# A change to a kernel

A Trainium2 kernel in raw Bass for eight cores. Each change is traced through the code before it is run; then its result is given, and at the end why.

## The inputs

From the reference program:

~~~python
D_MODEL = 1024
BATCH = 8
SEQ = 2048
DEPTH = 2
N_A_LAYERS = DEPTH // 2
N_B_LAYERS = DEPTH - N_A_LAYERS
D_FF = 2816
LRU_WIDTH = D_MODEL
LRU_BLOCKS = 4
LRU_BLOCK_WIDTH = LRU_WIDTH // LRU_BLOCKS
CONV_WIDTH = 4
RG_C = 8.0
N_HEADS = 8
QK_DIM = 64
V_DIM = 2 * QK_DIM
KV_WIDTH = N_HEADS * (2 * QK_DIM + V_DIM)
ROPE_THETA = 10000.0
Q_BLOCK = 128
EPS = 1e-6
kernel_name = "yoco_hawk_diffattn_macaron"
def setup_inputs(seed: int = 0) -> dict:
    key = jax.random.key(seed)
    ks = jax.random.split(key, 32)
    f32 = jnp.float32
    nrm = lambda k, shape, fan_in: jax.random.normal(k, shape, f32) * (fan_in ** -0.5)
    gain = lambda k, shape: 1.0 + 0.02 * jax.random.normal(k, shape, f32)
    small = lambda k, shape: 0.01 * jax.random.normal(k, shape, f32)
    R = LRU_WIDTH
    u = jax.random.uniform(ks[14], (N_A_LAYERS, R), f32, 0.9, 0.999)
    a0 = u ** (1.0 / RG_C)
    rg_lambda = jnp.log(a0) - jnp.log1p(-a0)
    return {
        "x": jax.random.normal(ks[0], (BATCH, SEQ, D_MODEL), f32),
        "ffn1_norm": gain(ks[1], (DEPTH, D_MODEL)),
        "ffn1_w_in": nrm(ks[2], (DEPTH, D_MODEL, 2 * D_FF), D_MODEL),
        "ffn1_w_out": nrm(ks[3], (DEPTH, D_FF, D_MODEL), D_FF),
        "mix_norm": gain(ks[4], (DEPTH, D_MODEL)),
        "ffn2_norm": gain(ks[5], (DEPTH, D_MODEL)),
        "ffn2_w_in": nrm(ks[6], (DEPTH, D_MODEL, 2 * D_FF), D_MODEL),
        "ffn2_w_out": nrm(ks[7], (DEPTH, D_FF, D_MODEL), D_FF),
        "rg_w_in": nrm(ks[8], (N_A_LAYERS, D_MODEL, 2 * R), D_MODEL),
        "rg_b_in": small(ks[9], (N_A_LAYERS, 2 * R)),
        "rg_conv_w": nrm(ks[10], (N_A_LAYERS, CONV_WIDTH, R), CONV_WIDTH),
        "rg_conv_b": small(ks[11], (N_A_LAYERS, R)),
        "rg_gate_w": nrm(ks[12], (N_A_LAYERS, LRU_BLOCKS, LRU_BLOCK_WIDTH, 2 * LRU_BLOCK_WIDTH), LRU_BLOCK_WIDTH),
        "rg_gate_b": small(ks[13], (N_A_LAYERS, LRU_BLOCKS, 2 * LRU_BLOCK_WIDTH)),
        "rg_lambda": rg_lambda,
        "rg_w_out": nrm(ks[15], (N_A_LAYERS, R, D_MODEL), R),
        "rg_b_out": small(ks[16], (N_A_LAYERS, D_MODEL)),
        "kv_norm": gain(ks[17], (D_MODEL,)),
        "w_kv": nrm(ks[18], (D_MODEL, KV_WIDTH), D_MODEL),
        "diff_w_q": nrm(ks[19], (N_B_LAYERS, D_MODEL, N_HEADS * 2 * QK_DIM), D_MODEL),
        "diff_lambda": 0.1 * jax.random.normal(ks[20], (N_B_LAYERS, 4, QK_DIM), f32),
        "diff_subln": gain(ks[21], (N_B_LAYERS, V_DIM)),
        "diff_w_o": nrm(ks[22], (N_B_LAYERS, N_HEADS * V_DIM, D_MODEL), N_HEADS * V_DIM),
        "final_norm": gain(ks[23], (D_MODEL,)),
    }
~~~

## The kernel

This version passes the check below. Parts that the changes do not touch are left out, as marked.

~~~python
import math
from contextlib import ExitStack
import numpy as np
import ml_dtypes
import concourse.bass as bass
import concourse.mybir as mybir
from concourse.bass_utils import run_bass_kernel_spmd
F32 = mybir.dt.float32
BF16 = mybir.dt.bfloat16
AF = mybir.ActivationFunctionType
ALU = mybir.AluOpType
AX = mybir.AxisListType
T = 2048
D = 1024
KD = 8
FF = 2816
NFF = 22
NB = 512
NTB = 4
EPS = 1e-6
# ... lines 21 to 38 left out
FGROUPS = [[0, 1, 2, 3], [4, 5, 6, 7, 8], [9, 10, 11, 12, 13], [14, 15, 16, 17], [18, 19, 20, 21]]
# ... lines 40 to 42 left out
GAINS = [("ffn1_norm0",), ("mix_norm0",), ("ffn2_norm0",), ("ffn1_norm1",), ("mix_norm1",),
         ("ffn2_norm1",), ("final_norm",)]
class Count:
    def __init__(self, sem, step=1):
        self.sem = sem
        self.step = step
        self.n = 0
        self.at = {}
    def up(self, name):
        self.n += self.step
        self.at[name] = self.n
        return self.sem, self.step
# ... lines 55 to 57 left out
class Queue:
    def __init__(self, eng, counting):
        self.eng = eng
        self.counting = counting
        self.seen = {}
        self.held = None
    def wait_ge(self, count, name):
        if self.counting:
            return
        v = count.at[name]
        if self.seen.get(count, 0) >= v:
            return
        self.seen[count] = v
        if self.held is not None:
            self.eng.wait_ge(*self.held)
        self.held = (count.sem, v)
    def go(self, ins):
        if self.held is not None:
            ins._wait_ge(*self.held)
            self.held = None
        return ins
    def end(self):
        if self.held is not None:
            self.eng.wait_ge(*self.held)
# ... lines 82 to 160 stand in the diff
                yield "ca", 0, 0
# ... lines 162 to 176 stand in the diff
    yield "xe", 0, 3, 6
    yield "ca", 0, 2
# ... lines 179 to 185 left out
    for i in range(NHALF):
        j = i + 1
        more = j < NHALF
        tb = i // 2 - 1
# ... lines 190 to 218 left out
        yield "gb", i, 3, last
        yield "ge", i, 3, last
# ... lines 221 to 232 stand in the diff
        yield "ex", i, 0
        if more:
# ... lines 235 to 265 left out
        if out:
            yield "oe", tb, 6, 7
            yield "oe", tb, 7, 6
# ... lines 269 to 278 stand in the diff
            yield "xm", j + 1, 0, 0
            yield "xm", j + 1, 1, 1
# ... lines 281 to 286 left out
            if i % 2:
                yield "gb", j, 1, 7
# ... lines 289 to 296 stand in the diff
    out = []
    for kind, which in kinds:
# ... lines 299 to 305 left out
class Filler:
    def __init__(self, units, banks):
        self.units = list(units)
        self.banks = banks
        self.now = None
        self.n = 0
        self.credit = 0.0
        self.between = []
# ... lines 314 to 345 left out
    def flush(self):
        for st in self.emit(1e9):
            yield st
        self.credit = 0.0
def kv_order():
    yield ("rope",)
# ... lines 352 to 366 stand in the diff
    for st in f.flush():
        yield st
    yield ("ones1",)
    todo = []
# ... lines 371 to 375 left out
    for i in range(n):
# ... lines 377 to 386 left out
                    yield st
            yield "s", i + 1
# ... lines 389 to 396 stand in the diff
        if p == 3 and (hd, qb, kt) == (0, 2, 0):
            for m in FGROUPS[0]:
# ... lines 399 to 402 left out
        for due, st in [t for t in todo if t[0] <= i]:
# ... lines 404 to 407 left out
        todo = [t for t in todo if t[0] > i]
# ... lines 409 to 413 left out
    for due, st in todo:
# ... lines 415 to 417 left out
            yield st
    held, f.between = f.between, []
# ... lines 420 to 427 stand in the diff
    for st in late:
        yield st
    for st in f.flush():
        yield st
BLOCKS = []
# ... lines 433 to 440 left out
def build_program():
    nc = bass.Bass("TRN2", target_bir_lowering=False)
    def dram_in(name, shape, dt=F32):
        return nc.dram_tensor(name, list(shape), dt, kind="ExternalInput").ap()
    xT = dram_in("xT", [D, T])
    cvec_d = dram_in("cvec", [128, NCV])
# ... lines 447 to 453 stand in the diff
    rg_w_out = dram_in("rg_w_out", [1, D, D])
    w_pair = {k: dram_in(n, [4, 128, KD, 256]) for k, n in (("Q", "wq_pairs"), ("K", "wk_pairs"), ("V", "wv_pairs"))}
# ... lines 456 to 458 left out
    with ExitStack() as es:
        es.enter_context(nc.allow_low_precision("bf16 matmul operands, fp32 accumulation"))
        def region(name, nbytes):
            return es.enter_context(nc.sbuf_tensor(name, [128, nbytes // 4], F32))[:]
# ... lines 463 to 480 left out
        def PS(i, a=0, b=NB):
            return PSUM[:, i * NB + a:i * NB + b]
        def cv(name, c=0, n=1):
            return CVB[:, CV[name] + c:CV[name] + c + n]
# ... lines 485 to 490 stand in the diff
        HT2 = view(R1, 0, F32, (KD, T))
        XN0 = view(R1, 0, BF16, (KD, T))
        XN2 = view(R0, 0, BF16, (KD, T))
        XC = view(R1, 32768, BF16, (KD, T))
# ... lines 495 to 500 left out
        def root(k, tb):
            return ROOT3[tb] if k == 3 else ROOT5[tb % 2] if k == 5 else RSTD[tb % 2]
        G = view(R2, 0, BF16, (5, T))
        WIN_A = [view(R2, 20480 + i * 4096, BF16, (2, KD, 128)) for i in range(4)]
        WIN_B = [view(R1, 32768 + i * 4096, BF16, (2, KD, 128)) for i in range(4)]
        WIN_OF = [WIN_A, WIN_B, WIN_A, WIN_A]
        WOUT = [view(R2, 36864 + i * 2048, BF16, (D,)) for i in range(10)]
        OUTS = [view(R0, 32768 + i * 16384, F32, (KD, NB)) for i in range(2)]
# ... lines 509 to 520 left out
        XST = [view(R2, 16384 + i * 1024, BF16, (NB,)) for i in range(4)]
        WP = {"Q": view(R2, 20480, BF16, (KD, 256)), "K": view(R2, 24576, BF16, (KD, 256)),
              "V": view(R2, 28672, BF16, (KD, 256))}
        VVB = [view(R2, 32768, BF16, (16, 2, 130)), view(R0, 32768, BF16, (16, 2, 130))]
        KTB = [view(R2, 41088, BF16, (2, T)), view(R0, 41088, BF16, (2, T))]
        QTB = [view(R2, 49280, BF16, (2, T)), view(R0, 49280, BF16, (2, T))]
        PT = [view(R2, 57472 + i * 2048, BF16, (2, NB)) for i in range(3)]
        TT4 = [view(R2, 63616 + i * 2048, F32, (NB,)) for i in range(5)]
        DLAM = view(R2, 71808, F32, (256,))
        OP = view(R2, 73856, F32, (4, 128))
        SQF = view(R0, 57472, F32, (4, 128))
        OSB = view(R0, 59520, F32, (8, 129))
        ONB = [view(R0, 63680, BF16, (4, 128)), view(R2, 75904, BF16, (4, 128))]
        OT = view(R0, 0, BF16, (8, T))
        WO = view(R2, 0, BF16, (KD, D))
        WOF = [view(R2, 20480 + i * 4096, F32, (D,)) for i in range(2)]
# ... lines 537 to 543 stand in the diff
        wri_v = rg_w_in[0].rearrange("(kc p) n -> p kc n", p=128)
        counters = []
        def counter(name, step=1):
            counters.append(Count(es.enter_context(nc.semaphore(name)), step))
            return counters[-1]
        cvec_in, c16_in, rope_in, dlam_in = (counter(n, 16) for n in ("cvec_in", "c16_in", "rope_in", "dlam_in"))
        x_in = [counter("x_in%d" % i, 16) for i in range(NTB + 1)]
        win_in = [counter("win_in%d" % i, 16) for i in range(4)]
# ... lines 552 to 559 left out
        stored = [counter("stored%d" % i, 16) for i in range(2)]
        squared, summed, logged, rooted, normed = (counter(n) for n in ("squared", "summed", "logged", "rooted", "normed"))
        up, gated, mixed, down, added = (counter(n) for n in ("up", "gated", "mixed", "down", "added"))
        setup = counter("setup")
# ... lines 564 to 571 left out
        proj_ps, v_sb, turned, rot = (counter(n) for n in ("proj_ps", "v_sb", "turned", "rot"))
# ... lines 573 to 575 left out
        def walk():
            for name in STAGES:
# ... lines 578 to 585 left out
                        yield st
# ... lines 587 to 609 stand in the diff
                return q.go(e.matmul(out, lhsT, rhs, start=first, stop=final, skip_group_check=shared))
            def fill(bank, count, name):
                if emptied[bank]:
                    q.wait_ge(*emptied[bank])
                emptied[bank] = (count, name)
# ... lines 615 to 627 stand in the diff
                    WIN = WIN_OF[s]
                    XN = XN2 if s == 3 else XN0
# ... lines 630 to 659 stand in the diff
                    _, i, c, bank = st
# ... lines 661 to 663 left out
                    for kc in range(KD):
                        ins = matmul(PS(bank), WRB[:, kc, ch * 128:(ch + 1) * 128], XN0[:, kc, ts(i // 2)], kc == 0, kc == KD - 1)
                    ins.then_inc(*gate_ps.up((i, c)))
                elif what == "gt":
# ... lines 668 to 671 left out
                    for half in range(2):
                        bank = 2 + 2 * jj + half
                        fill(bank, acts if half else opened, ("r", i, c) if half else (i, c))
                        for kk in range(2):
                            lo = half * 256 + jj * 128
# ... lines 677 to 726 left out
                elif what == "pv":
# ... lines 728 to 741 left out
                    for t, mp in order:
# ... lines 743 to 749 left out
                        ins = matmul(PS(bank, (a % 3) * 129, (a % 3) * 129 + 129), PT[i % 3][:, mp, t * 128:(t + 1) * 128],
                                     VVB[p % 2][:, kt, hd, 0:129], opens, kt == 4 * qb + t, True)
                    ins.then_inc(*pv_ps.up(i))
                elif what == "turn":
# ... lines 754 to 756 left out
                    for t in range(4):
                        ins = q.go(e.transpose(PTR[bank][:, t, :], ONB[BLOCKS.index(b) % 2][:, t, :], IDENT))
                    ins.then_inc(*tr_ps.up(b))
            q.end()
        def scalar(e, counting):
            q = Queue(e, counting)
            pair = 0
            def act(out, in_, func, bias=0.0, scale=1.0):
# ... lines 765 to 806 stand in the diff
                    _, s, m, tb = st
# ... lines 808 to 810 left out
                    act(SG[pair], PS(2 * pair), AF.Silu).then_inc(*gated.up((s, m, tb)))
# ... lines 812 to 906 left out
        def vector(e, counting):
# ... lines 908 to 911 left out
            held = {}
# ... lines 913 to 917 left out
            def stt(out, in0, s, in1, op0, op1):
                return q.go(e.scalar_tensor_tensor(out, in0, s, in1, op0, op1))
            def tensor_tensor(out, in0, in1, op):
                return q.go(e.tensor_tensor(out, in0, in1, op))
            q.wait_ge(cvec_in, 0)
# ... lines 923 to 929 stand in the diff
                        q.wait_ge(up, ({1: 0, 3: 1, 4: 2}[k], NFF - 1, tb))
                    elif k == 2:
                        q.wait_ge(gate_ps, (2 * tb + 1, 3))
                    elif k == 5:
                        q.wait_ge(proj_ps, ("O", tb, KD - 1))
                    elif k == 6:
                        if tb == 0:
                            q.wait_ge(pv_ps, len(ASTEPS) - 1)
# ... lines 938 to 952 stand in the diff
                    j = FGROUPS[gi].index(m)
                    q.wait_ge(gated, (s, m, tb))
                    if gi:
                        q.wait_ge(down, (s, gi - 1, KD - 1, tb))
                        if s == 2 and gi == 1:
                            q.wait_ge(normed, (3, 3, "kv_norm", KD - 1))
                    elif s == 1:
                        if tb == 0:
                            if m < 2:
                                q.wait_ge(gates_ps, (NHALF - 1, 3))
                            else:
                                q.wait_ge(down, ("r", NTB - 1, KD - 1))
                    elif s and m == 0 and tb == 0:
                        q.wait_ge(down, (s - 1, len(FGROUPS) - 1, KD - 1, NTB - 1))
                        if s == 3:
                            q.wait_ge(proj_ps, ("O", 3, KD - 1))
                    if s == 3 and gi == 1:
                        q.wait_ge(summed, (5, 3, KD - 1))
# ... lines 971 to 985 stand in the diff
                    tensor_scalar(dv("hgb", 0, 16), cv("rg_gate_b", 0, 16), 0.5, None, ALU.mult)
                    q.go(e.memset(dv("hist", 0, 24), 0.0))
                    q.go(e.memset(dv("hst", 0, 8), 0.0)).then_inc(*setup.up(0))
# ... lines 989 to 1020 left out
                elif what == "oe":
                    _, tb, mo, bank = st
                    q.wait_ge(down, ("r", tb, mo))
                    stt(HT0[:, mo, ts(tb)], PS(bank), cv("rg_b_out", mo), HT0[:, mo, ts(tb)], ALU.add, ALU.add).then_inc(*added.up(("r", tb, mo)))
                elif what == "rope":
                    q.wait_ge(down, final_down(2, NTB - 1))
                    q.go(e.memset(VVB[0][:, :, :, 128:129], 1.0)).then_inc(*ones_set.up(0))
                elif what == "ones1":
                    for tb in range(NTB):
                        q.wait_ge(spilled[tb], 0)
                    q.go(e.memset(VVB[1][:, :, :, 128:129], 1.0)).then_inc(*ones_set.up(1))
                elif what == "lambda":
                    lp = TT4[0]
                    q.wait_ge(normed, (4, NTB - 1, "mix_norm1", KD - 1))
                    q.wait_ge(turned, ("K", 0, NTB - 1, 1))
                    q.wait_ge(dlam_in, 0)
                    tensor_tensor(lp[:, 0:64], DLAM[:, 0:64], DLAM[:, 64:128], ALU.mult)
                    tensor_tensor(lp[:, 64:128], DLAM[:, 128:192], DLAM[:, 192:256], ALU.mult).then_inc(*lam.up("products"))
                    q.wait_ge(lam, "products")
                    for i in range(2):
                        ins = q.go(e.tensor_reduce(dv("lam_s", i), lp[:, 64 * i:64 * i + 64], AX.X, ALU.add))
                    ins.then_inc(*lam.up("sums"))
# ... lines 1043 to 1047 left out
                elif what == "done":
                    _, unit, bank = st
                    if unit[0] == "O":
                        _, tb, mo = unit
# ... lines 1052 to 1054 left out
                    elif unit[0] != "V":
# ... lines 1056 to 1060 left out
                        q.wait_ge(proj_ps, unit)
                        if held.get("rot"):
                            q.wait_ge(rot, held["rot"])
                        if half == 0:
                            if unit == ("K", 0, 0, 0):
                                q.wait_ge(mixed, (2, NFF - 1, NTB - 1))
                                q.wait_ge(normed, (4, 1, "mix_norm1", KD - 1))
                            if unit == ("Q", 0, 0, 0):
                                q.wait_ge(lam, "sums")
                            tensor_tensor(ta, PS(bank), cosr, ALU.mult)
                            tensor_tensor(tc, PS(bank), sinr, ALU.mult).then_inc(*turned.up(unit))
                            held["half"] = (ta, tc)
                        else:
                            tensor_tensor(ta, PS(bank), sinr, ALU.mult)
                            tensor_tensor(tc, PS(bank), cosr, ALU.mult).then_inc(*turned.up(unit))
# ... lines 1076 to 1116 left out
                    tensor_tensor(SQF, OP, OP, ALU.mult).then_inc(*epi.up(("sq", b)))
# ... lines 1118 to 1135 left out
        def gpsimd(e, counting):
            q = Queue(e, counting)
            for st in walk():
                what = st[0]
                if what == "win":
# ... lines 1141 to 1143 left out
                    else:
                        if s == 1:
                            q.wait_ge(x_ps, (NHALF - 1, 3))
                        elif s == 3:
                            q.wait_ge(wo_sb, 7)
# ... lines 1149 to 1155 stand in the diff
                        q.wait_ge(down, (s, GROUP_OF[m - 10], KD - 1, NTB - 1))
                    elif s == 1 and m == 0:
                        q.wait_ge(down, ("r", NTB - 1, KD - 1))
                    elif s == 2 and m == 0:
                        q.wait_ge(down, final_down(1, NTB - 1))
# ... lines 1161 to 1209 left out
                elif what == "s":
# ... lines 1211 to 1213 left out
                    if j >= 0:
                        for mp in range(2):
                            c0 = 128 * j
                            q.wait_ge(probs, (i, mp))
                            q.go(e.tensor_tensor(PT[i % 3][:, mp, c0:c0 + 128], PT[i % 3][:, mp, c0:c0 + 128], TRI, ALU.mult)).then_inc(*masked.up((i, mp)))
            q.end()
        def sync(e, counting):
            q = Queue(e, counting)
            xx = 0
            q.go(e.dma_start(out=CVB, in_=cvec_d)).then_inc(*cvec_in.up(0))
            q.go(e.dma_start(out=C16, in_=c16_d.rearrange("p (a b) -> p a b", a=3))).then_inc(*c16_in.up(0))
# ... lines 1225 to 1242 stand in the diff
                    q.go(e.dma_start(out=ROPE, in_=rope_d.rearrange("p (a t) -> p a t", a=2))).then_inc(*rope_in.up(0))
                elif what == "done" and st[1][0] in "KQ" and st[1][3] == 1:
# ... lines 1245 to 1247 left out
                    dst = (KTB if kind == "K" else QTB)[p % 2]
# ... lines 1249 to 1254 left out
                    for hf in range(2):
                        for hm in range(4):
                            q0 = (hm % 2) * 64 + hf * 32
                            ins = q.go(e.dma_start(out=dst[q0:q0 + 32, hm // 2, ts(tb)], in_=XST[2 * x + hf][hm * 32:hm * 32 + 32, :]))
                            ins.then_inc(*rot_in[x].up((kind, p, tb)))
                            rot_in[x].at[(kind, p)] = rot_in[x].n
                elif what == "reload":
# ... lines 1262 to 1265 left out
                    q.wait_ge(proj_ps, ("K", 3, NTB - 1, 1))
                    q.go(e.dma_start(out=HT2[:, :, ts(tb)], in_=hs_d[tb])).then_inc(*reloaded[tb].up(0))
                elif what == "wo":
                    hh = st[1]
                    if hh >= 2:
                        q.wait_ge(wo_sb, hh - 2)
# ... lines 1272 to 1279 stand in the diff
        for c in counters:
            c.n = 0
# ... lines 1282 to 1298 left out
def _host_consts():
# ... lines 1300 to 1308 left out
    kk = np.arange(128)[:, None]
    qq = np.arange(128)[None, :]
    c16[:, 2, :] = (qq >= kk).astype(np.float32)
    return rope, c16.reshape(128, 384).astype(ml_dtypes.bfloat16)
# ... lines 1313 to 1318 stand in the diff
        vec = np.asarray(vec, dtype=np.float32).reshape(-1)
        n = vec.shape[0] // 128
# ... lines 1321 to 1334 left out
def run(inputs, cores=8, trace=False):
# ... lines 1336 to 1341 left out
    w_kv = np.asarray(inputs["w_kv"], dtype=np.float32).reshape(D, 8, 256)
    wv = np.ascontiguousarray(w_kv[:, :, 128:256]).reshape(KD, 128, 4, 256)
# ... lines 1344 to 1352 stand in the diff
        "rg_w_out": np.ascontiguousarray(inputs["rg_w_out"], dtype=np.float32),
        "wq_pairs": _pair_cols(inputs["diff_w_q"][0]),
# ... lines 1355 to 1370 left out
~~~

## The check

Each version is built for the chip and then run in the instruction-level simulator with its race detector on. The run must end, and the outputs must be finite and agree with the reference within bounds. A version can fail by a data race, a semaphore race, a deadlock, NaN or inf, wrong values, a read of memory that it has not written, or a refusal by the build. The simulator fills memory that was never written with NaN and refuses most reads of bytes that still belong to an earlier tile.

## Change 1, to the kernel above

~~~diff
--- before.py
+++ after.py
@@ -82,79 +82,151 @@
             self.held = None
 IN_NORM = {0: 0, 1: 2, 2: 3, 3: 5}
 OUT_NORM = {0: 1, 1: 3, 2: 4, 3: 6}
+LAST = len(FGROUPS) - 1
+HALVES = (4, 5)
+def width(tb):
+    return NB if tb < NTB else NB // 2
+def n2(k, tb, lo=0, hi=KD):
+    return [("n2", k, tb, c) for c in range(lo, hi)]
+def norm1(k, tb, bank=7):
+    for c in range(KD):
+        yield "sq", k, tb, c
+    for c in range(KD):
+        yield "nm", k, tb, c, bank
+    yield "rt", k, tb, bank
+def late_norm(k, tb, bank=7):
+    return [("nm", k, tb, c, bank) for c in range(5, KD)] + [("rt", k, tb, bank)]
+def laid(steps, side, kinds, each):
+    side = list(side)
+    for st in steps:
+        yield st
+        if st[0] in kinds:
+            for _ in range(each):
+                if side:
+                    yield side.pop(0)
+    for st in side:
+        yield st
+class Banks:
+    def __init__(self, banks):
+        self.banks = banks
+        self.n = 0
+    def next(self):
+        self.n += 1
+        return self.banks[self.n % len(self.banks)]
+def ffn_head(s):
+    k = IN_NORM[s]
+    first = FGROUPS[0]
+    if s == 0:
+        for st in norm1(0, 0):
+            yield st
+        for st in n2(0, 0):
+            yield st
+        yield "up", 0, first[0], 0
+        yield "up", 0, first[1], 0
+        for tb in range(1, NTB):
+            if tb > 1:
+                for m in first[:2]:
+                    yield "up", 0, m, tb - 1
+            for c in range(4):
+                yield "sq", 0, tb, c
+            yield "up", 0, first[2], tb - 1
+            for c in range(4):
+                yield "nm", 0, tb, c, 7
+            for c in range(4, KD):
+                yield "sq", 0, tb, c
+            yield "up", 0, first[3], tb - 1
+            for c in range(4, KD):
+                yield "nm", 0, tb, c, 7
+            yield "rt", 0, tb, 7
+            for st in n2(0, tb):
+                yield st
+        for m in first:
+            yield "up", 0, m, NTB - 1
+        return
+    units = [("up", s, m, tb) for tb in range(NTB) for m in first if (s, tb) != (1, 0) or m >= 2]
+    if s == 1:
+        side = late_norm(2, 3) + n2(2, 2) + n2(2, 3)
+    elif s == 2:
+        side = late_norm(3, 3) + n2(3, 3) + [("kv", tb, c) for tb in range(NTB) for c in range(KD)]
+    else:
+        side = n2(5, 2) + [("sq", 5, 3, c) for c in range(4)]
+        for c in range(4):
+            side += [("nm", 5, 3, c, 7), ("sq", 5, 3, c + 4)]
+        side += [("nm", 5, 3, c, 7) for c in range(4, KD)] + [("rt", 5, 3, 7)] + n2(5, 3)
+    for st in laid(units, side, ("up",), 3 if s < 3 else 5):
+        yield st
 def ffn_order(s):
-    k = IN_NORM[s]
     if s < 3:
         for m in FGROUPS[0] if s != 1 else ():
             yield "win", s, m
         for m in FGROUPS[0]:
             yield "wout", s, m
-    if s == 0:
-        for st in norm1(0, 0):
-            yield st
-        yield "n2", 0, 0
-        for st in norm1(0, 1):
-            yield st
-    for tb in range(NTB):
-        for m in FGROUPS[0]:
-            if (s, tb) != (1, 0) or m >= 2:
-                yield "up", s, m, tb
-        if s == 0:
-            if tb < 3:
-                yield "n2", 0, tb + 1
-            if tb < 2:
-                for st in norm1(0, tb + 2):
-                    yield st
-        elif tb == 0:
-            yield "n2", k, 2
-            for st in norm1(k, 3):
-                yield st
-        elif tb == 1:
-            yield "n2", k, 3
-        if s == 2 and tb:
-            for t in ((), (0,), (1, 2), (3,))[tb]:
-                yield "kv", t
+    for st in ffn_head(s):
+        yield st
+    banks = Banks([4, 5, 6])
     for m in (4, 5, 6):
         yield "win", s, m
-    for gi, grp in enumerate(FGROUPS):
-        final = gi == len(FGROUPS) - 1
+    for gi, grp in enumerate(FGROUPS[:LAST]):
         for m in grp if gi else ():
             if m + 3 < NFF:
                 yield "win", s, m + 3
-            for tb in range(NTB) if not final else ():
+            for tb in range(NTB):
                 yield "up", s, m, tb
-        if not final:
-            for m in FGROUPS[gi + 1]:
-                yield "wout", s, m
-            for mo in range(KD):
-                for tb in range(NTB):
-                    yield "down", s, gi, mo, tb
-            continue
-        if s == 0:
-            yield ("rg_weights",)
-        k = OUT_NORM[s]
-        for tb in range(NTB):
-            if tb:
-                yield "sq", k, tb - 1
-            yield "up", s, grp[0], tb
-            if (s, tb) == (0, 3):
-                yield "xm", 0, 0, 6
-            yield "up", s, grp[1], tb
-            if tb:
-                yield "n1", k, tb - 1, 7
-            if (s, tb) == (0, 1):
-                yield ("setup",)
-            if tb >= 2:
-                yield "n2", k, tb - 2
-            if (s, tb) == (0, 3):
+        for m in FGROUPS[gi + 1]:
+            yield "wout", s, m
+        for mo in range(KD):
+            for tb in range(NTB):
+                yield "down", s, gi, mo, tb, banks.next()
+    for st in ffn_end(s):
+        yield st
+def ffn_end(s):
+    k = OUT_NORM[s]
+    grp = FGROUPS[LAST]
+    banks = Banks([4, 5] if s == 0 else [4, 5, 6])
+    for m in grp:
+        if m + 3 < NFF:
+            yield "win", s, m + 3
+        yield "up", s, m, 0
+    if s == 0:
+        yield ("rg_weights",)
+        yield ("setup",)
+    for tb in range(NTB):
+        more = tb + 1 < NTB
+        if more:
+            yield "up", s, grp[0], tb + 1
+        if tb:
+            for st in n2(k, tb - 1, 3, 6):
+                yield st
+        if (s, tb) == (0, 2):
+            yield "xm", 0, 0, 6
+        if s == 3 and not more:
+            for st in closing():
+                yield st
+            return
+        for mo in range(KD):
+            yield "down", s, LAST, mo, tb, banks.next()
+            if tb and mo in (3, 6):
+                yield "n2", k, tb - 1, 6 + mo // 6
+            yield "sq", k, tb, mo
+            if mo >= 3:
+                yield "nm", k, tb, mo - 3, 7
+        if more:
+            yield "up", s, grp[1], tb + 1
+            yield "nm", k, tb, 5, 7
+            if (s, tb) == (0, 2):
                 yield "hi", 0, 0
                 yield "xe", 0, 0, 6
                 yield "cv", 0, 0
                 yield "hi", 0, 1
                 yield "xm", 0, 1, 6
-            for m in grp[2:]:
-                yield "up", s, m, tb
-            if (s, tb) == (0, 3):
+            yield "up", s, grp[2], tb + 1
+            yield "nm", k, tb, 6, 7
+            yield "nm", k, tb, 7, 7
+            yield "rt", k, tb, 7
+            yield "up", s, grp[3], tb + 1
+            for st in n2(k, tb, 0, 3):
+                yield st
+            if (s, tb) == (0, 2):
                 yield "xe", 0, 1, 6
                 yield "cv", 0, 1
                 yield "hi", 0, 2
@@ -162,15 +234,37 @@
                 yield "ca", 0, 1
                 yield "xm", 0, 2, 6
                 yield "xe", 0, 2, 6
-            for mo in range(KD):
-                yield "down", s, gi, mo, tb
-def norm1(k, tb, bank=7):
-    yield "sq", k, tb
-    yield "n1", k, tb, bank
+def closing():
+    a, b = HALVES
+    for mo in range(KD):
+        yield "down", 3, LAST, mo, a, 4 + mo % 2
+        if mo in (3, 6):
+            yield "n2", 6, NTB - 2, 6 + mo // 6
+        yield "sq", 6, a, mo
+        if mo >= 3:
+            yield "nm", 6, a, mo - 3, 7
+    for mo in range(KD):
+        yield "down", 3, LAST, mo, b, 4 + mo % 2
+        if mo < 3:
+            yield "nm", 6, a, mo + 5, 7
+        if mo == 2:
+            yield "rt", 6, a, 7
+        yield "sq", 6, b, mo
+        if mo >= 3:
+            yield "nm", 6, b, mo - 3, 6
+        if mo >= 4:
+            for st in n2(6, a, 2 * mo - 8, 2 * mo - 6):
+                yield st
+    for st in late_norm(6, b, 6):
+        yield st
+    for st in n2(6, b):
+        yield st
 NHALF = 2 * NTB
 def rg_order():
     yield "gt", 0, 0
     yield "gt", 0, 1
+    for st in late_norm(1, 3):
+        yield st
     yield "cv", 0, 2
     yield "hi", 0, 3
     yield "xm", 0, 3, 6
@@ -221,12 +315,9 @@
         if out:
             yield "om", tb, 0, 7
             yield "om", tb, 1, 6
-        if i == 0:
-            yield "n2", 1, 1
-        elif i in (1, 3):
-            yield "n2", 1, 2 + i // 2
-        elif i in (5, 7):
-            yield "n2", 2, i // 2 - 2
+        if i in (1, 5, 7):
+            for st in n2(1, 3) if i == 1 else n2(2, i // 2 - 2):
+                yield st
         if out:
             yield "oe", tb, 0, 7
             yield "om", tb, 2, 7
@@ -269,10 +360,7 @@
         if i == 6:
             for m in FGROUPS[0]:
                 yield "win", 1, m
-        if i == 1:
-            for st in norm1(1, 3):
-                yield st
-        elif i % 2:
+        if i % 2 and i > 1:
             for st in norm1(2, i // 2 - 1):
                 yield st
         if j + 1 < NHALF:
@@ -289,8 +377,11 @@
     yield "up", 1, 0, 0
     yield "up", 1, 1, 0
     for mo in range(KD):
-        yield "om", 3, mo, 6 + mo % 2
-        yield "oe", 3, mo, 6 + mo % 2
+        yield "om", 3, mo, 4 + mo % 3
+        yield "oe", 3, mo, 4 + mo % 3
+        yield "sq", 2, 3, mo
+        if mo >= 3:
+            yield "nm", 2, 3, mo - 3, 7
 ASTEPS = [(p, hd, qb, kt) for p in range(3) for hd in range(2) for qb in range(NTB) for kt in range(4 * qb + 4)]
 ASTEPS += [(3, hd, qb, kt) for qb in range(NTB) for hd in range(2) for kt in range(4 * qb + 4)]
 def proj_units(p, kinds):
@@ -352,15 +443,11 @@
     for kind in ("V", "K", "Q"):
         yield "w", kind, 0
     f = Filler(proj_units(0, [("V", range(12))])[:-1], [0, 1, 2, 3])
-    for st in f.flush():
-        yield st
-    yield "n2", 4, 2
-    for st in norm1(4, 3):
+    for st in laid(f.flush(), late_norm(4, 3) + n2(4, 3), ("done",), 2):
         yield st
     f = Filler(proj_units(0, [("K", range(NTB))]), [0, 1, 2, 3])
     for st in f.flush():
         yield st
-    yield "n2", 4, 3
 def attn_order():
     yield ("lambda",)
     f = Filler(proj_units(0, [("Q", range(NTB)), ("V", range(12, 16))]), [0, 1, 2, 3])
@@ -389,8 +476,8 @@
         for st in f.emit((9.0 if kt == 0 else 1.7) if p < 3 else (4.0 if kt == 0 else 1.5)):
             wo = wo or st == ("free", "Q", 3)
             yield st
-            if st[0] == "n1":
-                todo.append((i + 3, ("n2", 5, st[2])))
+            if st[0] == "rt":
+                todo += [(i + 3, step) for step in n2(5, st[2])]
         if (wo or p == 3) and hh < 8:
             yield "wo", hh
             hh += 1
@@ -420,8 +507,8 @@
     late = []
     for st in f.flush():
         yield st
-        if st[0] == "n1":
-            late.append(("n2", 5, st[2]))
+        if st[0] == "rt":
+            late += n2(5, st[2])
     f.between = held
     for st in f.emit(4 * KD):
         yield st
@@ -447,7 +534,7 @@
     rope_d = dram_in("rope", [128, 2 * T])
     dlam_d = dram_in("dlam", [128, 256])
     c16_d = dram_in("c16", [128, 384], BF16)
-    ffn_w_in = {"ffn1": dram_in("ffn1_w_in", [2, D, 2 * FF]), "ffn2": dram_in("ffn2_w_in", [2, D, 2 * FF])}
+    ffn_w_in = {"ffn1": dram_in("ffn1_w_in", [2, NFF, 128, 2 * KD * 128]), "ffn2": dram_in("ffn2_w_in", [2, NFF, 128, 2 * KD * 128])}
     ffn_w_out = {"ffn1": dram_in("ffn1_w_out", [2, FF, D]), "ffn2": dram_in("ffn2_w_out", [2, FF, D])}
     rg_w_in = dram_in("rg_w_in", [1, D, 2 * D])
     rg_gate_w = dram_in("rg_gate_w", [1, 4, 256, 512])
@@ -485,6 +572,8 @@
         def dv(name, c=0, n=1):
             return DVB[:, DV[name] + c:DV[name] + c + n]
         def ts(tb):
+            if tb >= NTB:
+                return slice(T - NB + (tb - NTB) * NB // 2, T - NB // 2 + (tb - NTB) * NB // 2)
             return slice(tb * NB, (tb + 1) * NB)
         ONESM, IDENT, TRI = C16[:, 0, :], C16[:, 1, :], C16[:, 2, :]
         HT0 = view(R0, 0, F32, (KD, T))
@@ -537,7 +626,7 @@
         PTR = {b: view(PSUM, b * 2048, BF16, (4, 128)) for b in (6, 7)}
         xT_v = xT.rearrange("(c p) t -> p c t", p=128)
         outT_v = outT.rearrange("(c p) t -> p c t", p=128)
-        w_in_v = [ffn_w_in["ffn%d" % w][l].rearrange("(kc p) (two m n) -> p two kc m n", p=128, two=2, m=NFF)
+        w_in_v = [ffn_w_in["ffn%d" % w][l]
                   for w, l in ((1, 0), (2, 0), (1, 1), (2, 1))]
         w_out_v = [ffn_w_out["ffn%d" % w][l].rearrange("(m p) n -> p m n", p=128)
                    for w, l in ((1, 0), (2, 0), (1, 1), (2, 1))]
@@ -587,23 +676,25 @@
                 else:
                     for st in attn_order():
                         yield st
-            yield "n2", 6, 2
-            for st in norm1(6, 3):
-                yield st
-            yield "n2", 6, 3
         def before(k, tb):
+            if tb == HALVES[0]:
+                return (k, NTB - 2)
             return (k, tb - 1) if tb else (k - 1, NTB - 1)
         def chunk_before(i, c):
             return (i, c - 1) if c else (i - 1, 3)
         def final_down(s, tb):
-            return (s, len(FGROUPS) - 1, KD - 1, tb)
+            return (s, LAST, KD - 1, tb)
+        def whole(tb):
+            return min(tb, NTB - 1)
+        def out_cols(tb):
+            lo = (tb - NTB) * NB // 2 if tb >= NTB else 0
+            return slice(lo, lo + width(tb))
         def h_final(k, tb, c):
             if k == 2 or k == 5:
                 return ("r" if k == 2 else "o", tb, c)
             return "f", {1: 0, 3: 1, 4: 2, 6: 3}[k], len(FGROUPS) - 1, c, tb
         def tensor(e, counting):
             q = Queue(e, counting)
-            po = 0
             pair = 0
             emptied = {i: () for i in range(8)}
             def matmul(out, lhsT, rhs, first, final, shared=False):
@@ -615,13 +706,14 @@
             q.wait_ge(c16_in, 0)
             for st in walk():
                 what = st[0]
-                if what == "n1":
-                    _, k, tb, bank = st
+                if what == "nm":
+                    _, k, tb, c, bank = st
                     sq = SQ5 if k == 5 else SQ
-                    fill(bank, logged, (k, tb))
-                    for c in range(KD):
-                        q.wait_ge(squared, (k, tb, c))
-                        matmul(PS(bank), ONESM, sq[c % 4], c == 0, c == KD - 1).then_inc(*summed.up((k, tb, c)))
+                    n = width(tb)
+                    if c == 0:
+                        fill(bank, logged, (k, tb))
+                    q.wait_ge(squared, (k, tb, c))
+                    matmul(PS(bank, 0, n), ONESM, sq[c % 4][:, 0:n], c == 0, c == KD - 1).then_inc(*summed.up((k, tb, c)))
                 elif what == "up":
                     _, s, m, tb = st
                     k = IN_NORM[s]
@@ -630,30 +722,28 @@
                     pp = pair
                     pair = 1 - pair
                     q.wait_ge(win_in[m % 4], (s, m))
-                    q.wait_ge(normed, (k, tb, GAINS[k][0], KD - 1))
                     for half in range(2):
                         fill(2 * pp + half, mixed, (s, m, tb))
                         for kc in range(KD):
+                            q.wait_ge(normed, (k, tb, GAINS[k][0], kc))
                             ins = matmul(PS(2 * pp + half), WIN[m % 4][:, half, kc, :], XN[:, kc, ts(tb)], kc == 0, kc == KD - 1)
                     ins.then_inc(*up.up((s, m, tb)))
                 elif what == "down":
-                    _, s, gi, mo, tb = st
+                    _, s, gi, mo, tb, bank = st
                     grp = FGROUPS[gi]
-                    bank = 4 + po % 2
-                    po += 1
                     fill(bank, added, ("f", s, gi, mo, tb))
                     for j, m in enumerate(grp):
                         q.wait_ge(wout_in[m % 10], (s, m))
-                        q.wait_ge(mixed, (s, m, tb))
-                        ins = matmul(PS(bank), WOUT[m % 10][:, mo * 128:(mo + 1) * 128], G[:, j, ts(tb)], j == 0, j == len(grp) - 1)
+                        q.wait_ge(mixed, (s, m, whole(tb)))
+                        ins = matmul(PS(bank, 0, width(tb)), WOUT[m % 10][:, mo * 128:(mo + 1) * 128], G[:, j, ts(tb)], j == 0, j == len(grp) - 1)
                     ins.then_inc(*down.up((s, gi, mo, tb)))
                 elif what == "xm":
                     _, i, c, bank = st
                     ch = 4 * (i % 2) + c
                     q.wait_ge(wri_in[0], 0)
-                    q.wait_ge(normed, (1, i // 2, "mix_norm0", KD - 1))
                     fill(bank, hist_out, (i, c))
                     for kc in range(KD):
+                        q.wait_ge(normed, (1, i // 2, "mix_norm0", kc))
                         ins = matmul(PS(bank), WRX[:, kc, ch * 128:(ch + 1) * 128], XN0[:, kc, ts(i // 2)], kc == 0, kc == KD - 1)
                     ins.then_inc(*x_ps.up((i, c)))
                 elif what == "gb":
@@ -765,42 +855,40 @@
                 return q.go(e.activation(out, in_, func, bias=bias, scale=scale))
             for st in walk():
                 what = st[0]
-                if what == "sq" or what == "n1":
-                    k, tb = st[1:3]
+                if what == "sq":
+                    _, k, tb, c = st
                     HT = HT2 if k >= 5 else HT0
                     sq = SQ5 if k == 5 else SQ
-                    if what == "sq" and tb == 0:
+                    if tb == 0 and c == 0:
                         if k == 5:
                             q.wait_ge(turned, ("Q", 3, NTB - 1, 1))
                             for r in rot_in:
                                 q.wait_ge(r, ("Q", 3))
                         elif k == 6:
                             q.wait_ge(pv_ps, len(ASTEPS) - 1)
-                    for c in range(4) if what == "sq" else range(4, KD):
-                        if k:
-                            q.wait_ge(added, h_final(k, tb, c))
-                        else:
-                            q.wait_ge(x_in[4 if (tb, c // 4) == (0, 1) else tb], 0)
-                        if c >= 4:
-                            q.wait_ge(summed, (k, tb, c - 4))
-                        elif (k, tb) != (0, 0):
-                            q.wait_ge(summed, before(k, tb) + (c + 4,))
-                        act(sq[c % 4], HT[:, c, ts(tb)], AF.Square).then_inc(*squared.up((k, tb, c)))
-                    if what == "sq":
-                        continue
-                    bank = st[3]
-                    out = root(k, tb)
+                    if k:
+                        q.wait_ge(added, h_final(k, tb, c))
+                    else:
+                        q.wait_ge(x_in[4 if (tb, c // 4) == (0, 1) else tb], 0)
+                    if c >= 4:
+                        q.wait_ge(summed, (k, tb, c - 4))
+                    elif (k, tb) != (0, 0):
+                        q.wait_ge(summed, before(k, tb) + (c + 4,))
+                    act(sq[c % 4][:, 0:width(tb)], HT[:, c, ts(tb)], AF.Square).then_inc(*squared.up((k, tb, c)))
+                elif what == "rt":
+                    _, k, tb, bank = st
+                    out = root(k, tb)[:, 0:width(tb)]
                     q.wait_ge(summed, (k, tb, KD - 1))
                     if (k, tb) > (0, 1):
                         kk, t2 = (k, tb - 2) if tb >= 2 else (k - 1, tb + 2)
-                        q.wait_ge(normed, (kk, t2, GAINS[kk][0], KD - 1))
+                        q.wait_ge(normed, (kk, 1 if t2 == NTB - 1 and k == 6 else t2, GAINS[kk][0], KD - 1))
                     if k == 3 and tb >= 2:
                         q.wait_ge(down, (1, 2, KD - 1, NTB - 1))
                     elif k == 4:
                         q.wait_ge(normed, (3, tb % 2, "kv_norm", KD - 1))
                         if tb == 3:
                             q.wait_ge(rot, ("K", 0, NTB - 1))
-                    act(out, PS(bank), AF.Ln, bias=EPS).then_inc(*logged.up((k, tb)))
+                    act(out, PS(bank, 0, width(tb)), AF.Ln, bias=EPS).then_inc(*logged.up((k, tb)))
                     q.wait_ge(logged, (k, tb))
                     act(out, out, AF.Exp, scale=-0.5).then_inc(*rooted.up((k, tb)))
                 elif what == "up":
@@ -923,7 +1011,7 @@
             for st in walk():
                 what = st[0]
                 if what == "n2":
-                    _, k, tb = st
+                    _, k, tb, c = st
                     HT = HT2 if k >= 5 else HT0
                     q.wait_ge(rooted, (k, tb))
                     if k in (1, 3, 4):
@@ -938,15 +1026,16 @@
                             q.wait_ge(tr_ps, BLOCKS[-1])
                             q.wait_ge(on_sb, BLOCKS[-1])
                         if tb >= 2:
-                            q.wait_ge(stored[tb % 2], tb - 2)
-                    for c in range(KD):
-                        dst = OUTS[tb % 2][:, c, :] if k == 6 else (XN2 if k == 5 else XN0)[:, c, ts(tb)]
-                        stt(dst, HT[:, c, ts(tb)], cv(GAINS[k][0], c), root(k, tb), ALU.mult, ALU.mult).then_inc(*normed.up((k, tb, GAINS[k][0], c)))
+                            q.wait_ge(stored[whole(tb) % 2], whole(tb) - 2)
+                    if k == 6:
+                        dst = OUTS[whole(tb) % 2][:, c, out_cols(tb)]
+                    else:
+                        dst = (XN2 if k == 5 else XN0)[:, c, ts(tb)]
+                    stt(dst, HT[:, c, ts(tb)], cv(GAINS[k][0], c), root(k, tb)[:, 0:width(tb)], ALU.mult, ALU.mult).then_inc(*normed.up((k, tb, GAINS[k][0], c)))
                 elif what == "kv":
-                    tb = st[1]
+                    _, tb, c = st
                     q.wait_ge(up, (1, NFF - 1, NTB - 1))
-                    for c in range(KD):
-                        stt(XC[:, c, ts(tb)], HT0[:, c, ts(tb)], cv("kv_norm", c), root(3, tb), ALU.mult, ALU.mult).then_inc(*normed.up((3, tb, "kv_norm", c)))
+                    stt(XC[:, c, ts(tb)], HT0[:, c, ts(tb)], cv("kv_norm", c), root(3, tb), ALU.mult, ALU.mult).then_inc(*normed.up((3, tb, "kv_norm", c)))
                 elif what == "up":
                     _, s, m, tb = st
                     gi = GROUP_OF[m]
@@ -971,15 +1060,14 @@
                     tensor_tensor(G[:, j, ts(tb)], SG[pair], PS(2 * pair + 1), ALU.mult).then_inc(*mixed.up((s, m, tb)))
                     pair = 1 - pair
                 elif what == "down":
-                    _, s, gi, mo, tb = st
+                    _, s, gi, mo, tb, bank = st
                     HT = HT2 if s == 3 else HT0
                     q.wait_ge(down, (s, gi, mo, tb))
                     if gi:
-                        q.wait_ge(added, ("f", s, gi - 1, mo, tb))
+                        q.wait_ge(added, ("f", s, gi - 1, mo, whole(tb)))
                     elif s == 2:
                         q.wait_ge(normed, (3, tb, "kv_norm", KD - 1))
-                    stt(HT[:, mo, ts(tb)], PS(4 + (held.setdefault("po", 0)) % 2), 0.5, HT[:, mo, ts(tb)], ALU.mult, ALU.add).then_inc(*added.up(("f", s, gi, mo, tb)))
-                    held["po"] += 1
+                    stt(HT[:, mo, ts(tb)], PS(bank, 0, width(tb)), 0.5, HT[:, mo, ts(tb)], ALU.mult, ALU.add).then_inc(*added.up(("f", s, gi, mo, tb)))
                 elif what == "setup":
                     q.wait_ge(expd, 1)
                     tensor_scalar(dv("c8h", 0, 8), dv("tmp", 0, 8), -4.0, None, ALU.mult)
@@ -1149,7 +1237,7 @@
                             q.wait_ge(pv_ps, LAST_OF[(5, NTB - 1)])
                         if s:
                             q.wait_ge(win_in[m % 4], (s - 1, m + 20 if m < 2 else m + 16))
-                    q.go(e.dma_start(out=WIN_OF[s][m % 4], in_=w_in_v[s][:, :, :, m, :])).then_inc(*win_in[m % 4].up((s, m)))
+                    q.go(e.dma_start(out=WIN_OF[s][m % 4], in_=w_in_v[s][m].rearrange("p (a b c) -> p a b c", a=2, b=KD))).then_inc(*win_in[m % 4].up((s, m)))
                 elif what == "wout":
                     _, s, m = st
                     if m >= 10:
@@ -1225,18 +1313,19 @@
             for h in range(2):
                 q.go(e.dma_start(out=HT0[:, 4 * h:4 * h + 4, 0:NB], in_=xT_v[:, 4 * h:4 * h + 4, 0:NB])).then_inc(*x_in[4 * h].up(0))
             for tb in range(1, NTB):
+                q.wait_ge(win_in[tb if tb > 1 else 0], (0, tb if tb > 1 else 0))
                 q.go(e.dma_start(out=HT0[:, :, ts(tb)], in_=xT_v[:, :, ts(tb)])).then_inc(*x_in[tb].up(0))
             for st in walk():
                 what = st[0]
-                if what == "n2" and st[1] == 4:
+                if what == "n2" and st[1] == 4 and st[3] == KD - 1:
                     tb = st[2]
                     for c in range(KD):
                         q.wait_ge(added, h_final(4, tb, c))
                     q.go(e.dma_start(out=hs_d[tb], in_=HT0[:, :, ts(tb)])).then_inc(*spilled[tb].up(0))
-                elif what == "n2" and st[1] == 6:
-                    tb = st[2]
-                    q.wait_ge(normed, (6, tb, "final_norm", KD - 1))
-                    q.go(e.dma_start(out=outT_v[:, :, ts(tb)], in_=OUTS[tb % 2])).then_inc(*stored[tb % 2].up(tb))
+                elif what == "n2" and st[1] == 6 and st[3] % 4 == 3:
+                    _, _, tb, c = st
+                    q.wait_ge(normed, (6, tb, "final_norm", c))
+                    q.go(e.dma_start(out=outT_v[:, c - 3:c + 1, ts(tb)], in_=OUTS[whole(tb) % 2][:, c - 3:c + 1, out_cols(tb)])).then_inc(*stored[whole(tb) % 2].up(tb))
                 elif what == "rope":
                     q.wait_ge(down, final_down(2, NTB - 1))
                     q.go(e.dma_start(out=DLAM, in_=dlam_d)).then_inc(*dlam_in.up(0))
@@ -1272,8 +1361,8 @@
                     else:
                         q.wait_ge(proj_ps, ("Q", 3, NTB - 1, 1))
                     q.go(e.dma_start(out=WOF[hh % 2], in_=w_o[0][hh * 128:(hh + 1) * 128, :])).then_inc(*wof_in[hh % 2].up(hh))
-            for tb in range(NTB):
-                q.wait_ge(stored[tb % 2], tb)
+            for tb in (0, 1, 2) + HALVES:
+                q.wait_ge(stored[whole(tb) % 2], tb)
             q.end()
         for program in (tensor, scalar, vector, gpsimd, sync):
             program(Blank(), True)
@@ -1313,6 +1402,9 @@
 def _pair_cols(w):
     w = np.asarray(w, dtype=np.float32).reshape(KD, 128, 4, 2, 2, 2, 32)
     return np.ascontiguousarray(w.transpose(2, 1, 0, 5, 3, 4, 6)).reshape(4, 128, KD, 256)
+def _column_blocks(w):
+    w = np.asarray(w, dtype=np.float32).reshape(2, KD, 128, 2, NFF, 128)
+    return np.ascontiguousarray(w.transpose(0, 4, 2, 3, 1, 5)).reshape(2, NFF, 128, 2 * KD * 128)
 def _pack_cvec(inp):
     cv = np.zeros((128, NCV), dtype=np.float32)
     def put(name, vec):
@@ -1344,9 +1436,9 @@
     shared = {
         "cvec": cvec, "rope": rope, "c16": c16,
         "dlam": np.ascontiguousarray(np.broadcast_to(np.asarray(inputs["diff_lambda"][0], dtype=np.float32).reshape(1, 256), (128, 256))),
-        "ffn1_w_in": np.ascontiguousarray(inputs["ffn1_w_in"], dtype=np.float32),
+        "ffn1_w_in": _column_blocks(inputs["ffn1_w_in"]),
         "ffn1_w_out": np.ascontiguousarray(inputs["ffn1_w_out"], dtype=np.float32),
-        "ffn2_w_in": np.ascontiguousarray(inputs["ffn2_w_in"], dtype=np.float32),
+        "ffn2_w_in": _column_blocks(inputs["ffn2_w_in"]),
         "ffn2_w_out": np.ascontiguousarray(inputs["ffn2_w_out"], dtype=np.float32),
         "rg_w_in": np.ascontiguousarray(inputs["rg_w_in"], dtype=np.float32),
         "rg_gate_w": np.ascontiguousarray(inputs["rg_gate_w"], dtype=np.float32),
~~~

### Trace

1. Hunks in order.
- Order generators: `sq`, `nm`, `n2`, `kv` become per-chunk steps, with one `rt` per block. `ffn_head`, `ffn_end`, `closing`, `laid`, `Banks` are new, "down" carries its bank (4, 5, 6), norm sums use bank 7 (6 for the last half).
- `rg_order`: `late_norm(1, 3)` at the front; `om`/`oe` on banks 4 to 6, with `sq`/`nm` of norm 2, block 3.
- `kv_order`: `late_norm(4, 3) + n2(4, 3)` is laid beside the V units; the trailing `"n2", 4, 3` after K goes.
- `attn_order`: triggers on "rt" instead of "n1".
- `ffn*_w_in` becomes `[2, NFF, 128, 2048]`, packed by `_column_blocks`.
- `ts`, `width`, `whole`, `out_cols`, `before`: half blocks 4 and 5.
- tensor: `nm` per chunk, waits per `kc`. scalar: `sq` and `rt`. vector: `n2`, `kv`, `down`.
- sync: x loads wait on `win_in`, output stores come in two DMAs per block, final waits run over (0, 1, 2, 4, 5).

2. Weight layout. Does the new DMA deliver the tile that `WIN[m % 4][:, half, kc, :]` expects? The host reshapes to (l, kc, p, two, m, n) and transposes by (0, 4, 2, 3, 1, 5), giving l, m, p, two, kc, n. The device splits 2048 as a=2, b=8, c=128 per partition. These agree. It is a casting DMA on gpsimd, where the Trainium skill puts casts.

3. x loads. For tb=1 sync waits `win_in[0]`, (0, 0), value 16; for tb=2 and 3 it waits slots 2 and 3. The next increment of slot 3 is win(0, 7), which by the ring follows up(0, 3, 3). That needs x block 3, loaded after the wait. No cycle and no mixed increment.

4. `ffn_head(0)`. tb=1: up(0,0,0), up(0,1,0), sq 0..3, up m2 of block 0, nm 0..3, sq 4..7, up m3, nm 4..7, rt, n2. Does `sq` 4 find its producer? It waits `summed (0,1,0)`, and nm 0 precedes it in the walk. tb=3 has the same shape with block 2, and the last loop emits block 3. `rt` of (0, 3) waits normed (0, 1), emitted two trips earlier. It closes.

5. `ffn_end`. s=0, tb=0: down mo, sq mo, nm mo-3. At mo=7, `sq` waits summed 3, which nm emitted at mo=6. Bank 7 is claimed at c=0 by `fill(bank, logged, (k, tb))`, while the downs use 4 and 5 and the `xm` steps use 6, so an open sum in bank 7 is not disturbed. At tb=3 `more` is false after nm 4, and `late_norm(1, 3)` supplies nm 5..7 and rt. The two `gt` steps before it use banks 2 to 5.

6. `ffn_head(1)`. Fourteen ups with three side steps each; side is 4 + 8 + 8. The first up of block 2 is the seventh unit, after 18 side steps, so n2(2, 2) is complete. For s=2 norm (3, 3) ends after 12 side steps, four ups, well before the ups of block 3. For s=3 n2(5, 2) ends within two ups. Every up finds its norm earlier in the walk.

7. `closing`. Half a: down, sq, nm 0..4; half b: nm a 5..7, rt a at mo=2, nm b on bank 6. sq(6, b, 0) waits summed (6, 4, 4), emitted at a's mo=7. For rt of (6, 5), `t2` is 3 and is replaced by 1, so the last reader of RSTD[1], normed (6, 1), is waited for. For (6, 1) the same expression gives (5, 1) instead of (5, 3), but root 5 lives in `ROOT5`, not in RSTD. No fault.

8. `kv_order`. Vector now meets n2(4, 3) where? `laid(f.flush(), late_norm(4, 3) + n2(4, 3), ("done",), 2)` exhausts its side list before it returns, so nm 5..7, rt(4, 3) and n2(4, 3, 0..7) all stand in the walk before `Filler(proj_units(0, [("K", range(NTB))]), ...)`. Previously only the norm preceded K and `"n2", 4, 3` came after it.

What does rt(4, 3) wait for on scalar? The retained lines read `elif k == 4:` then `if tb == 3:` `q.wait_ge(rot, ("K", 0, NTB - 1))`. This wait sits ahead of the Ln that posts `logged` and the Exp that posts `rooted (4, 3)`.

Who supplies rot for ("K", 0, 3)? The increment itself is in left-out lines, but the name is the rotation of K pair 0, block 3, whose inputs are products that vector writes in "done": `tensor_tensor(ta, PS(bank), sinr, ALU.mult)` and the next line with `.then_inc(*turned.up(unit))`, unit ("K", 0, 3, 1). Those K units occur only in the second Filler.

9. Following the wait. Could `seen` drop it? `wait_ge` skips only if scalar already waited for an equal or larger rot value. No printed earlier scalar step waits on rot, and a larger value would lie still later in the stream.

Vector at n2(4, 3, 0) executes `q.wait_ge(rooted, (k, tb))`. Its stream is in order, so no K "done" runs until that is met. Scalar's Ln waits for rot of K block 3. That rot waits for vector's K products. The circle is vector n2(4, 3) → scalar rt(4, 3) → rot ("K", 0, 3) → vector done ("K", 0, 3, ·), behind n2(4, 3). In the old order vector reached K first and n2 afterwards, so the same scalar wait was satisfiable.

Semaphores are cumulative, so could other increments fill rot? The V branch is separate from the K/Q rotation branch, and Q comes in `attn_order`, after K. Nothing printed can raise rot that far.

10. Output stores. stored[1] gets 16, 32 for block 1, then 48, 64 for half 4 and 80, 96 for half 5. Vector's wait for 32 before half 4 is sound, since half 4's DMAs follow it. At the end sync waits 64 and then 96, yet nothing makes half 5's DMAs wait for half 4's. The Trainium skill says that two DMAs in flight on one semaphore can fill each other's count, so 64 may be met by different increments. That is a possible semaphore race, but it lies at the very end of the kernel.

11. Weighing. The circle at n2(4, 3) is certain on every schedule, since it rests on program order of two engines and on two semaphores. It is met midway, before attention, so the run would never reach the stores of step 10. Layout, banks and half-block indices hold where printed. The forecast is that vector and scalar stop against each other in the K/V phase and the run ends as a deadlock.

Verdict before the run: it deadlocks (chance of passing: 4 in 100).

### Result

The version deadlocked.

~~~text
DeadlockException: Deadlock detected!
simulate(): machine quiescent with 49 timeline(s) still parked — deadlock:
  core 0 I-15067: parked on SemWait { wait: SyncWait { sync_type: semaphore, id: 177, ant_name: Some("rot"), wait_mode: sem_ge_imm, wait_value: Some(4), wait_reg: None }, receive_overhead_ns: 8 }
  core 0 I-18032: parked on SemWait { wait: SyncWait { sync_type: semaphore, id: 147, ant_name: Some("rooted"), wait_mode: sem_ge_imm, wait_value: Some(20), wait_reg: None }, receive_overhead_ns: 11 }
  core 0 I-19757: parked on SemWait { wait: SyncWait { sync_type: semaphore, id: 174, ant_name: Some("proj_ps"), wait_mode: sem_ge_imm, wait_value: Some(20), wait_reg: None }, receive_overhead_ns: 8 }
[cut]
~~~

## Trying a fix

Steps 8 and 9 found this circle. The `rot` wait for 4 is scalar's for ("K", 0, 3), and `rooted` 20 is vector's `n2` of (4, 3). `proj_ps` 20 counts twelve V and eight K units. The repair must reverse the buffer handoff. Step 10's uncounted `stored` increments are mended too.

~~~diff
--- before.py
+++ after.py
@@ -887,6 +887,4 @@
                     elif k == 4:
                         q.wait_ge(normed, (3, tb % 2, "kv_norm", KD - 1))
-                        if tb == 3:
-                            q.wait_ge(rot, ("K", 0, NTB - 1))
                     act(out, PS(bank, 0, width(tb)), AF.Ln, bias=EPS).then_inc(*logged.up((k, tb)))
                     q.wait_ge(logged, (k, tb))
@@ -1153,5 +1151,5 @@
                             if unit == ("K", 0, 0, 0):
                                 q.wait_ge(mixed, (2, NFF - 1, NTB - 1))
-                                q.wait_ge(normed, (4, 1, "mix_norm1", KD - 1))
+                                q.wait_ge(normed, (4, NTB - 1, "mix_norm1", KD - 1))
                             if unit == ("Q", 0, 0, 0):
                                 q.wait_ge(lam, "sums")
@@ -1362,5 +1360,5 @@
                         q.wait_ge(proj_ps, ("Q", 3, NTB - 1, 1))
                     q.go(e.dma_start(out=WOF[hh % 2], in_=w_o[0][hh * 128:(hh + 1) * 128, :])).then_inc(*wof_in[hh % 2].up(hh))
-            for tb in (0, 1, 2) + HALVES:
+            for tb in (0, 1, 2) + HALVES[1:]:
                 q.wait_ge(stored[whole(tb) % 2], tb)
             q.end()
~~~

Norm (4, 3) no longer needs K, and the first K product waits for its last read of `RSTD[1]`, so the shared bytes, likely under `TT4`, pass in walk order. Sync's last wait on `stored[1]` counts all 96, leaving no uncounted increment. The risk is that the removed `rot` wait guarded something in a left-out line, or that the deadlock hid another race in the attention or closing phase. The first seems unlikely, the second possible. Chance of passing: 77 in 100.

The patched version failed with a data race.

~~~text
RaceCondition: Single-core race (core 0)
WRITE(R2) without proper synchronization with prior op READ(R2) which is DVE instruction #1220, but this WRITE is only synchronized with DVE instructions through #1219.
Prior Instruction I-18070 : DVE TensorTensor wait:S[rot_in1]>=128 out=[dt.bfloat16@R2_set+9216:[[39968, 128], [1, 512]]] in=[dt.float32@R2_set+15904:[[19984, 128], [1, 512]], dt.float32@R2_set+16928:[[19984, 128], [1, 512]]] op=AluOpType.subtract 
Current Instruction I-18072 : DVE TensorTensor wait:S[dlam_in]>=16 out=[dt.float32@R2_set+15904:[[19984, 128], [1, 64]]] in=[dt.float32@R2_set+17952:[[19984, 128], [1, 64]], dt.float32@R2_set+18016:[[19984, 128], [1, 64]]] op=AluOpType.mult 
~~~

### A second try, on top of the first

The first fault is gone: the run passes the circle and reaches "lambda", so another fault that the deadlock hid now shows. The current write at `R2_set+15904` is the product into `lp`, since 15904 times 4 is 63616, the start of `TT4[0]`. The prior read is the rotation's subtraction into `XST[2]` (9216 times 2 is 18432). Of vector's own counts "lambda" waits only for normed (4, 3) and turned ("K", 0, 3, 1), which reach #1219; the subtraction is #1220. The change moved `n2` of (4, 3) from after K to before it, so its count no longer covers the rotation. The repair must supply the wait on `rot` ("K", 0, 3), likely raised by the rotation's last operation. It belongs in "lambda", whose product reuses the bytes.

~~~diff
--- before.py
+++ after.py
@@ -1120,4 +1120,5 @@
                     q.wait_ge(normed, (4, NTB - 1, "mix_norm1", KD - 1))
                     q.wait_ge(turned, ("K", 0, NTB - 1, 1))
+                    q.wait_ge(rot, ("K", 0, NTB - 1))
                     q.wait_ge(dlam_in, 0)
                     tensor_tensor(lp[:, 0:64], DLAM[:, 0:64], DLAM[:, 64:128], ALU.mult)
~~~

The `rot` increment comes from earlier work on the same engine, and the K block 3 rotation stands before "lambda" in the stream, so the wait can be met. It orders the last reads of `TT4` before the product. No count changes. What remains is a further race in left-out attention lines that leaned on the old place of `n2` of (4, 3), or one in the new closing phase, which no run has reached yet. Chance of passing: 79 in 100.

The patched version passed the check.

The pass confirms both orders: norm (4, 3) no longer needs K, and "lambda" waits for the rotation. The patch cures both and keeps every move of the change. That `RSTD[1]` lies under `TT4` was a guess at left-out lines that the pass does not prove, and the `stored` edit was not tested alone. That the rotation's last operation raises `rot` also rests on a left-out line; the pass shows only that the count reaches past the subtraction that the detector named. In "lambda" the `turned` wait is now likely redundant. The patched version was not run on a chip.

## Why change 1 failed

The rule that decides the case comes from the code: each engine's stream is in order, so a step placed ahead of the work that its producer's wait needs can never be met. A chip would hang too: the Trainium skill (Debugging Trainium Hangs) names an unsatisfiable set of semaphore waits as a usual cause of a hang. Before the change, `"n2", 4, 3` came after K, so the same wait was harmless.

That place protected "lambda" as well. The second rule is that a wait on a count covers only the instructions up to the one that raises it. Once `n2` stood before K, neither of the waits on `normed` and `turned` reached the rotation's reads, and a later place in vector's stream was not enough for the detector.

The trace in hindsight. Steps 8 and 9 decided it. The increment of rot (steps 8, 9), the ring reuse in step 3 and the `gt` banks in step 5 rest on left-out lines; the first run settles the first. No step saw that "lambda" had leaned on the old place of `n2`.

Step 10's doubt was not put to a run, as the two failing runs stopped earlier. By the rule for such waits it was sound: half 5's increments are ordered neither after sync's wait for 64 on `stored[1]` nor after the increments it counts. The patched version drops that wait and keeps the one for 96. Its remaining lower waits, for 32 on either semaphore, are safe, because vector waits for those counts before the later stores can start.

To carry over. When a step is moved earlier in a shared walk, check every wait that it and its producers keep: each awaited increment must still come from a step whose engine is not stopped behind the moved one. Check also every later wait on the moved step's count, for work that it covered only by coming last.
